# A change to a kernel

A Trainium2 kernel in raw Bass. Each change is traced through the code before it is run; then its result is given, and at the end why.

## The inputs

From the reference program:

~~~python
D_MODEL = 1024
BATCH = 1
SEQ = 512
DEPTH = 2
GRID_W = 64
CTX_LEN = 256
HEAD_DIM = 64
NA_HEADS = 4
NA_WIN_R = 8
NA_WIN_C = 16
NA_QCB = 16
NA_BAND = 32
FNET_GROUPS = 4
FNET_GROUP_DIM = 64
SWA_HEADS = 4
SWA_KV_HEADS = 2
SWA_WINDOW = 128
SWA_BLOCK = 128
HGRN_HEADS = 4
HGRN_DK = 64
HGRN_DV = 64
HGRN_CHUNK = 64
ROPE_THETA = 10000.0
EPS = 1e-6
W_A = NA_HEADS * HEAD_DIM
W_B = FNET_GROUPS * FNET_GROUP_DIM
W_C = SWA_HEADS * HEAD_DIM
W_C_KV = SWA_KV_HEADS * HEAD_DIM
W_DK = HGRN_HEADS * HGRN_DK
W_DV = HGRN_HEADS * HGRN_DV
D_MIX = W_A + W_B + W_C + W_DV
IN_SPLITS = (W_A, W_A, W_A, W_B, W_C, W_C_KV, W_C_KV, W_DK, W_DK, W_DK, W_DV, W_DV)
D_IN = sum(IN_SPLITS)
D_FF = -(-8 * D_MODEL // (3 * 256)) * 256
kernel_name = "hybrid_natten_fnet_swa_hgrn2_dit"
F32 = jnp.float32
_drawn_inputs = setup_inputs
def setup_inputs(seed: int = 0) -> dict:
    key = jax.random.key(seed)
    ks = jax.random.split(key, 20)
    nrm = lambda k, shape, s: jax.random.normal(k, shape, F32) * s
    return {
        'x': nrm(ks[0], (BATCH, SEQ, D_MODEL), 1.0),
        'c': nrm(ks[1], (BATCH, D_MODEL), 1.0),
        'ctx': nrm(ks[2], (BATCH, CTX_LEN, D_MODEL), 1.0),
        'c_ctx': nrm(ks[3], (D_MODEL,), 1.0),
        'w_ada': nrm(ks[4], (DEPTH, D_MODEL, 6 * D_MODEL), 0.5 * D_MODEL ** -0.5),
        'b_ada': nrm(ks[5], (DEPTH, 6 * D_MODEL), 0.02),
        'g_pre_mix': 1.0 + nrm(ks[6], (DEPTH, D_MODEL), 0.1),
        'g_post_mix': 1.0 + nrm(ks[7], (DEPTH, D_MODEL), 0.1),
        'g_pre_ffn': 1.0 + nrm(ks[8], (DEPTH, D_MODEL), 0.1),
        'g_post_ffn': 1.0 + nrm(ks[9], (DEPTH, D_MODEL), 0.1),
        'w_in': nrm(ks[10], (DEPTH, D_MODEL, D_IN), D_MODEL ** -0.5),
        'w_out': nrm(ks[11], (DEPTH, D_MIX, D_MODEL), D_MIX ** -0.5),
        'na_rpb': nrm(ks[12], (DEPTH, NA_HEADS, 2 * NA_WIN_R - 1, 2 * NA_WIN_C - 1), 0.2),
        'w_fnet': nrm(ks[13], (DEPTH, W_B, W_B), W_B ** -0.5),
        'swa_sink': nrm(ks[14], (DEPTH, SWA_HEADS), 1.0),
        'hgrn_lb_logits': nrm(ks[15], (2, DEPTH, W_DK), 1.0),
        'hgrn_norm_g': 1.0 + nrm(ks[16], (DEPTH, W_DV), 0.1),
        'w_ffn_in': nrm(ks[17], (DEPTH, D_MODEL, 2 * D_FF), D_MODEL ** -0.5),
        'w_ffn_out': nrm(ks[18], (DEPTH, D_FF, D_MODEL), D_FF ** -0.5),
    }
def setup_inputs(seed=0):
    import zlib
    import numpy as np
    out = dict(_drawn_inputs(seed))
    spreads = {}
    factors = {'na_rpb': 8.0, 'swa_sink': 8.0, 'hgrn_lb_logits': 3.341}
    for name, (base, spread) in spreads.items():
        noise = np.random.default_rng([zlib.crc32(name.encode()), seed]).standard_normal(out[name].shape)
        drawn = base * np.exp(spread * noise) if base else spread * noise
        out[name] = __import__('jax').numpy.asarray(drawn.astype(out[name].dtype))
    for name, factor in factors.items():
        out[name] = (out[name] * factor).astype(out[name].dtype)
    return out
~~~

## The kernel

This version passes the check below. Parts that the changes do not touch are left out, as marked.

~~~python
from contextlib import ExitStack
import numpy as np
import concourse.bass as bass
from concourse import mybir
from concourse.alu_op_type import AluOpType as ALU
ACT = mybir.ActivationFunctionType
AX_X = mybir.AxisListType.X
F32 = mybir.dt.float32
F32R = mybir.dt.float32r
U8 = mybir.dt.uint8
P = 128
D = 1024
NC = D // P
LAT, CTX = 512, 256
TOK = LAT + CTX
DEPTH = 2
DFF = 2816
GRID_W, ROWS = 64, LAT // 64
HD = 64
EPS = 1e-6
NEG = -1e30
SCALE = HD ** -0.5
KA, VA, KS, VS, FF, FB, IV, QA, UB, QS, QD, GD = 0, 2, 4, 5, 6, 8, 10, 12, 14, 16, 18, 20
N_PROJ, N_PROJ_CTX = 22, 12
FFN_CHUNKS = (8, 8, 6)
RING = 3
# ... lines 27 to 31 left out
RPB_W = 64
RPB_PAD = 16
BAND = 32
BAND0 = (0, 8, 24, 32)
LEVELS = 7
KEYS = 640
# ... lines 38 to 41 left out
    at = {"proj": g}
# ... lines 43 to 54 left out
def backwards(ap):
    dims = [list(d) for d in ap.ap]
    step, n = dims[-1]
    return bass.AP(ap.tensor, ap.offset + step * (n - 1), dims[:-1] + [[-step, n]])
# ... lines 59 to 64 left out
def attention_plan(kind, layer):
    return [(True, t) for t in range(4)] + ([(False, t) for t in range(2)] if layer < DEPTH - 1 else [])
def hybrid_kernel(nc, xT, cvec, wstream, adaT, badaT, gT, rpb, wf, sink, lbT, hgT, dftL, dftC, dftD, rotm,
                  rope, swamask, namask, lvmask, sqc, out):
    with ExitStack() as ctx:
        def sem(name):
            return ctx.enter_context(nc.semaphore(name))
# ... lines 72 to 76 left out
        def at(name, shape, dt, base, off=0):
            return nc.alloc_sbuf_tensor_at(name, shape, dt, offset=base + off)
        CH = TOK * 4
        r_x, r_h, r_big, r_f = region(NC * CH), region(2 * NC * CH), region(N_PROJ * CH), region(NC * CH)
# ... lines 81 to 86 left out
        u_t = at("u_t", [P, N_PROJ, TOK], F32, r_big)
# ... lines 88 to 93 left out
        f_t = at("f_t", [P, NC, TOK], F32, r_f)
# ... lines 95 to 101 left out
        def small(name, shape, dt=F32):
            n = int(np.prod(shape[1:])) * (4 if dt == F32 else 1)
            small_top[0] += (n + 31) // 32 * 32
            assert small_top[0] <= 5700
            return at(name, shape, dt, r_sm, small_top[0] - (n + 31) // 32 * 32)
        consts = small("consts", [P, 3, P])
        ones, ident, blockones = consts[:, 0], consts[:, 1], consts[:, 2]
# ... lines 109 to 116 left out
        eps_c = small("eps_c", [P, 1])
        sinks = small("sinks", [P, DEPTH, 4])
        sink8 = small("sink8", [P, DEPTH, 4])
        lbc = small("lbc", [P, 2, DEPTH, 2])
        lb = small("lb", [P, 2, 2])
# ... lines 122 to 154 stand in the diff
        hkt = [at(f"hkt{p}", [P, 2, TOK], F32, *a) for p, a in enumerate(((r_h, 36864), (r_big, (UB - 1) * CH)))]
        hd = [at(f"hd{p}", [P, 2, TOK // 2], F32, r_h, 43008 + 3072 * p) for p in range(2)]
        hms = at("hms", [P, TOK], F32, r_h, 43008)
        hs = [at(f"hs{p}", [P, TOK], F32, r_f, (6 + p) * CH) for p in range(2)]
        hq = [at(f"hq{p}", [P, 2, TOK], F32, r_big, 2 * p * CH) for p in range(2)]
        hv = [at(f"hv{p}", [P, 6, P], F32, r_big, (KS + p) * CH) for p in range(2)]
        ho = [at(f"ho{p}", [P, TOK], F32, r_big, b * CH) for p, b in enumerate((UB + 1, QA))]
        hst = [at(f"hst{p}", [P, 2, 6, P], F32, *a) for p, a in enumerate(((r_big, QS * CH), (r_h, 6144)))]
# ... lines 163 to 171 stand in the diff
        bank_free = [sem(f"block_bank_free{u}") for u in range(2)]
        hid_hi_done, hid_lo_done = sem("hid_hi_done"), sem("hid_lo_done")
        ada_ld = [sem(f"ada_loaded{u}") for u in range(2)]
        ada_done, ada_copied = sem("ada_products_done"), sem("ada_copied")
        x_ld = [sem(f"x_loaded{k}") for k in range(2)]
        s_in, s_cin, s_cb = sem("inputs_loaded"), sem("c_loaded"), sem("c_activated")
        s_out = sem("output_stored")
        consts_done = sem("small_consts_done")
        dve_chain, act_chain, pool_chain = sem("dve_chain"), sem("act_chain"), sem("pool_chain")
        sq_sum = sem("squares_summed")
        ada_0_ld = [sem(f"ada_first_loaded{k}") for k in range(ADA_FIRST)]
        ada_0_done = sem("ada_first_done")
        sq_ready, sq_used = sem("squares_ready"), sem("squares_used")
        rstd_ready = sem("rstd_ready")
        scaled = sem("scaled_ready")
        hhi_ready, hlo_ready = sem("h_hi_ready"), sem("h_lo_ready")
        x_upd, pn_m = sem("x_updated"), sem("post_norm_scaled")
        mix_done = sem("mixer_done")
        fn_ld, fn_a, fn_abe = sem("fnet_loaded"), sem("fnet_channels"), sem("fnet_channels_copied")
        fn_t, fn_te, fn_o = sem("fnet_tokens"), sem("fnet_tokens_copied"), sem("fnet_out")
        at_ld, rope_ld = sem("swa_masks_loaded"), sem("rope_tables_loaded")
# ... lines 193 to 202 stand in the diff
        hg_ld, hg_gate, hg_mc = sem("hgrn_masks_loaded"), sem("hgrn_gates"), sem("hgrn_masks_converted")
        hg_f = sem("hgrn_gates_bounded")
        def by_pair(name):
            return [sem(f"{name}{p}") for p in range(2)]
# ... lines 207 to 215 left out
        TP = [tile_counts(l) for l in range(DEPTH)]
        full = [l < DEPTH - 1 for l in range(DEPTH)]
        width = [TOK if f else LAT for f in full]
        MIXERS = 4
        phases = [(kind, l) for l in range(DEPTH) for kind in ("na", "swa")]
        unit0, tile0 = {}, {}
        nu = nt = 0
# ... lines 223 to 229 stand in the diff
            return ha[p][:, 0, off:off + 1], TOK
        def facing(rows, m, blocks):
            step, n = rows.ap[1]
            return bass.AP(rows.tensor, rows.offset, [list(rows.ap[0]), [step + m, 2], [2 * m, blocks], [1, m]])
        def decay_across(p, i, off, blocks, back):
            a, rows = totals(p, i, off)
# ... lines 236 to 239 left out
        LEVEL_AT = [0, 0] + [TOK - (TOK >> i) for i in range(1, LEVELS)]
# ... lines 241 to 243 left out
        def _(sp):
            for v in range(2):
                sp.dma_start(c_b[:, v], bass.AP(cvec.tensor, v * D, [[0, P], [1, D]])).then_inc(s_cin, 16)
# ... lines 247 to 287 left out
        def _(pool):
# ... lines 289 to 294 left out
            def link(ins):
                chain[0] += 1
                ins.then_inc(pool_chain, 1)
                pool.wait_ge(pool_chain, chain[0])
# ... lines 299 to 309 left out
            for k in range(2):
                half = xT.rearrange("(k c p) t -> k p c t", k=2, p=P)[k]
                pool.dma_start(x[:, NC // 2 * k:NC // 2 * (k + 1)], half).then_inc(x_ld[k], 16)
            pool.dma_start(bada[:], badaT).then_inc(s_in, 16)
            pool.dma_start(gcol[:], gT).then_inc(s_in, 16)
            pool.dma_start(sinks[:], bass.AP(sink.tensor, 0, [[0, P], [4, DEPTH], [1, 4]])).then_inc(s_in, 16)
# ... lines 316 to 319 left out
            for l in range(DEPTH):
# ... lines 321 to 323 left out
                    pool.wait_ge(ada_0_done, 4 * ADA_FIRST)
                pool.dma_start(fn_d[:], dftD).then_inc(fn_ld, 16)
                pool.dma_start(fn_l[:], dftL).then_inc(fn_ld, 16)
                pool.dma_start(fn_c[:], dftC).then_inc(fn_ld, 16)
# ... lines 328 to 365 stand in the diff
                    for i in range(N_OUT // 2):
                        ada_loads(12 + i, 1)
                        squares(tp["wout"], 2 * i, 2, T)
# ... lines 369 to 373 left out
        def _(act):
            chain = [0]
            def link(ins):
                chain[0] += 1
                ins.then_inc(act_chain, 1)
                act.wait_ge(act_chain, chain[0])
# ... lines 380 to 414 left out
            def inverse_root(T):
                act.wait_ge(sq_used, nsq[0])
                link(act.activation(lnms[:, 0:T], ps[2][:, 0:T], ACT.Ln, bias=eps_c[:, 0:1], scale=1.0 / D))
                act.activation(rstd[:, 0:T], lnms[:, 0:T], ACT.Exp, scale=-0.5).then_inc(rstd_ready, 1)
            def late_mean_square(T):
                act.activation(lnms[:, 0:T], f_t[:, NC - 1, 0:T], ACT.Square).then_inc(sq_ready, 1)
                nsq[0] += 1
                inverse_root(T)
            def pre_norm(T, ready):
                mean_square(x, T, ready)
                for c in range(NC):
                    for lo, hi, v in STREAMS[:2 if T == TOK else 1]:
                        act.wait_ge(scaled, nn[0] + 1)
                        nn[0] += 1
                        act.activation(h_hi[:, c, lo:hi], tmp[:, c % 2, lo:hi], ACT.Identity,
                                       bias=col_sh[:, c, v:v + 1]).then_inc(hhi_ready, 1)
# ... lines 431 to 460 stand in the diff
            act.activation(c_b[:].rearrange("p v d -> p (v d)"), c_b[:].rearrange("p v d -> p (v d)"),
                           ACT.Silu).then_inc(s_cb, 1)
            for u in range(2):
                act.wait_ge(raw_ld[u], 16)
                act.activation(w_hi[:, u].rearrange("p c n -> p (c n)"), raw[:, u], ACT.Copy).then_inc(w_hi_done, 1)
            for l in range(DEPTH):
                tp, T = TP[l], width[l]
                if l == 0:
# ... lines 469 to 472 left out
                    act.activation(lbt[:], lbt[:], ACT.Exp).then_inc(consts_done, 1)
# ... lines 474 to 548 left out
        def _(pe):
# ... lines 550 to 590 left out
            def fourier(l):
# ... lines 592 to 594 left out
                for j in range(T // P):
                    if j >= 2:
                        pe.wait_ge(fn_abe, done + j - 1)
                    for b in range(2):
                        mm = pe.matmul(ps[j % 2][:, 256 * b:256 * b + 256], u_t[:, UB + b, P * j:P * j + P],
# ... lines 600 to 602 left out
                for b in range(2):
                    for lo, hi, m, tab in ((0, LAT, 4, fn_l), (LAT, TOK, 2, fn_c))[:2 if T == TOK else 1]:
                        for j in range(m):
                            for part in range(2):
                                mm = pe.matmul(ps[b][:, lo:hi],
                                               fn_ab[:, lo // P + j, 256 * b + P * part:256 * b + P * part + P],
                                               tab[:, j, part], start=j + part == 0, stop=j == m - 1 and part == 1)
                    mm.then_inc(fn_t, 1)
                pe.wait_ge(fn_te, 2 * (l + 1))
                for n in range(2):
                    for lo, hi, _ in STREAMS[:2 if T == TOK else 1]:
                        for b in range(2):
                            mm = pe.matmul(ps[2 + n][:, lo:hi], fn_w[:, b, P * n:P * n + P], fn_f[:, b, lo:hi],
                                           start=b == 0, stop=b == 1)
                    mm.then_inc(fn_o, 1)
# ... lines 618 to 693 stand in the diff
                    for j in range(6):
                        mm = pe.transpose(ps[2][:, P * j:P * j + P], u_t[:, VS, P * j:P * j + P], ident)
                    mm.then_inc(at_pre, 1)
                    pe.wait_ge(rope_ld, 32 * (l + 1))
                    for n, blk in enumerate((KS, QS, QS + 1)):
                        if n >= 2:
                            pe.wait_ge(rope_d, 3 * l + n - 1)
# ... lines 701 to 711 stand in the diff
                        transposes(s - 2)
                    if s >= 3:
                        pv(s - 3)
            def level_products(p, i, T):
                m = 1 << i
                bank = ps[2 * p + i % 2]
                for c in range(T // P):
                    for g in range(2):
                        k0 = P * c + 64 * g
                        for j in range(2):
                            r = slice(64 * j, 64 * j + 64)
                            dst = bank[64 * g:64 * g + 64, 512 * j + 64 * c:512 * j + 64 * c + 64]
                            if i == LEVELS - 1:
                                q = hq[p][r, 1 - g, P * c + 64 - 64 * g:P * c + 128 - 64 * g]
                            else:
                                q = hq[p][r, 0, k0:k0 + 64]
                                q = bass.AP(q.tensor, q.offset, [list(q.ap[0]), [2 * m, 32 // m], [TOK + m, 2], [1, m]])
                                dst = dst.rearrange("p (n two m) -> p n two m", two=2, m=m)
                            mm = pe.matmul(dst, hs[p][r, k0:k0 + 64], q, start=True, stop=True)
                return mm
            def hgrn(l):
                T = width[l]
                pe.wait_ge(mix_done, MIXERS * l + 3)
                for p in range(2):
                    for c in range(6):
                        mm = pe.transpose(ps[2 * p][:, P * c:P * c + P], u_t[:, IV + p, P * c:P * c + P], ident)
# ... lines 738 to 828 left out
        def _(dve):
            chain = [0]
            def link(ins):
                chain[0] += 1
                ins.then_inc(dve_chain, 1)
                dve.wait_ge(dve_chain, chain[0])
# ... lines 835 to 908 left out
            def post_norm(l, gt, g, T):
# ... lines 910 to 914 left out
                for c in range(NC + 1):
                    if c < NC:
                        for lo, hi, v in st:
                            dve.scalar_tensor_tensor(f_t[:, c, lo:hi], f_t[:, c, lo:hi], col_gg[:, c, v:v + 1],
                                                     rstd[:, lo:hi], ALU.mult, ALU.mult).then_inc(pn_m, 1)
                    if c:
                        dve.wait_ge(pn_m, nm[0] + c * len(st))
                        dve.tensor_tensor(x[:, c - 1, 0:T], x[:, c - 1, 0:T], f_t[:, c - 1, 0:T], ALU.add)\
                           .then_inc(x_upd, 1)
                nm[0] += NC * len(st)
                nx[0] += NC
                dve.wait_ge(x_upd, nx[0])
# ... lines 927 to 938 stand in the diff
                        m = na_m[:, cb].unsqueeze(1).to_broadcast([P, ROWS, BAND])
                        r = na_r[:, cb % 2].rearrange("p (r h c) -> p r h c", r=ROWS, h=4)[:, :, h]
                        ins = dve.scalar_tensor_tensor(v, r, 1.0 / SCALE, m, ALU.mult, ALU.add)
# ... lines 942 to 984 stand in the diff
                        src = src.rearrange("p (b r c) -> p b r c", r=ROWS, c=16)
                    else:
                        o = P * i if lat else LAT + P * i
                        dst = dst[:, :, o:o + P]
                        src = src.rearrange("p (b t) -> p b t", b=2)
                    dve.tensor_copy(dst, src).then_inc(at_o, 1)
                if kind == "na":
# ... lines 992 to 1029 stand in the diff
                T = width[l]
                nch = T // P
                dve.wait_ge(mix_done, MIXERS * l + 3)
                dve.wait_ge(hg_ld, 16 * (l + 1))
# ... lines 1034 to 1042 left out
                for p in range(2):
# ... lines 1044 to 1050 left out
                    for d in range(2):
                        ins = dve.tensor_tensor(hq[p][:, 1 - d, 0:T], u_t[:, QD + p, 0:T],
# ... lines 1053 to 1097 left out
                for d in (1, 0):
                    for p in range(2):
                        dve.wait_ge(hg_ds[p], 2 * l + 2 - d)
                        for j, c in enumerate(ORDER[d][:5]):
# ... lines 1102 to 1104 left out
                            else:
                                at0 = chunk_decay + c
# ... lines 1107 to 1109 left out
                for p in range(2):
                    dve.wait_ge(hg_rs[p], l + 1)
                    link(dve.scalar_tensor_tensor(hatt[p][:, 0, 0:T], ps[2 * p][:, 0:T], hgain[:, l, p:p + 1],
                                                  hkt[p][:, 1, 0:T], ALU.mult, ALU.mult))
# ... lines 1114 to 1120 stand in the diff
                ins.then_inc(consts_done, 1)
                dve.wait_ge(consts_done, 3)
                link(dve.tensor_tensor(lb1[:], lbt[:, 0], lbt[:, 1], ALU.add))
                link(dve.reciprocal(lb1[:], lb1[:]))
# ... lines 1125 to 1185 left out
ORDER = ((4, 5, 0, 1, 2, 3), (5, 4, 3, 2, 1, 0))
# ... lines 1187 to 1191 left out
    tiles = []
    swa = np.r_[0:64, 128:192, 64:128, 192:256] + 8 * P
# ... lines 1194 to 1216 left out
    first = d % 32 < 16
# ... lines 1218 to 1222 left out
    swa = np.zeros((P, 3, 640), f)
    for kind in range(3):
        rel = np.arange(384) - P * kind - d[:, None]
        swa[:, kind, :384] = np.where(np.abs(rel) <= 128, 0, NEG)
    na = np.zeros((P, 4, BAND), f)
    for cb in range(4):
# ... lines 1229 to 1269 left out
~~~

## The check

Each version is built for the chip and then run in the instruction-level simulator with its race detector on. The run must end, and the outputs must be finite and agree with the reference within bounds. A version can fail by a data race, a semaphore race, a deadlock, NaN or inf, wrong values, a read of memory that it has not written, or a refusal by the build. The simulator fills memory that was never written with NaN and refuses most reads of bytes that still belong to an earlier tile. The race detector takes semaphore waits and drains, with what follows from them, as order. Queue order serves between TensorE's matmuls and transposes, except in the row-tile case below; on another engine it does not order a compute instruction's write after an earlier compute instruction's read, whatever the distance. It also counts as data races, when nothing orders them, two engines on one PSUM bank and 32-partition quadrant, reads included; two matmuls from different row tiles of one tiling mode into one bank and quadrant; and two Pool instructions in which different Q7 cores both read or both write the same 16 partitions, the cores being counted from each operand's start partition. A wait on an engine's compute instruction covers its earlier compute instructions. Most reads of SBUF or PSUM bytes last written under another tensor's name are refused, padding included.

## Change 1, to the kernel above

~~~diff
--- before.py
+++ after.py
@@ -122,33 +122,30 @@
         lb1 = small("lb1", [P, 2, 2])
         lbt = small("lbt", [P, 2, 2, 2])
         hgain = small("hgain", [P, DEPTH, 2])
-        mx = small("mx", [P, 2])
-        nb = small("nb", [P, 4])
-        sums = small("sums", [P, 4])
-        rinv = small("rinv", [P, 1])
+        mx = small("mx", [P, 2, 2])
+        nb = small("nb", [P, 3, 2])
+        sums = small("sums", [P, 3, 2])
+        rinv = small("rinv", [P, 3, 2])
         fn_l = at("fn_l", [P, 4, 2, LAT], F32, r_f)
         fn_c = at("fn_c", [P, 2, 2, CTX], F32, r_f, 16384)
         fn_d = at("fn_d", [P, 2 * P], F32, r_f, 20480)
         fn_w = at("fn_w", [P, 2, 2 * P], F32, r_f, 21504)
         fn_ab = at("fn_ab", [P, 6, 4 * P], F32, r_h)
         fn_f = at("fn_f", [P, 2, TOK], F32, r_h, 12288)
-        s_sb = at("s_sb", [P, 4, 656], F32, r_h)
-        p_sb = at("p_sb", [P, 3, 656], F32, r_h, 10496)
-        pt_sb = at("pt_sb", [P, 2, 640], F32, r_h, 18368)
-        na_b = at("na_b", [P, 9, 256], F32, r_h, 23488)
-        na_v = at("na_v", [P, 2, 2, 256], F32, r_h, 32704)
-        na_vc = at("na_vc", [P, 2, 256], F32, r_h, 36800)
-        na_m = at("na_m", [P, 4, BAND], F32, r_h, 38848)
-        na_r = at("na_r", [P, 2, 1024], F32, r_h, 39360)
-        na_q = at("na_q", [P, 2, 2, 2, P], F32, r_f, 4 * CH)
-        na_qc = at("na_qc", [P, 2, 2, CTX], F32, r_f, 4 * CH + 4096)
-        na_vs = at("na_vs", [P, 2, 2, 256], F32, r_f, 6 * CH + 2048)
-        qz = at("qz", [P, 2, 2, TOK], F32, r_big)
-        sw_m = at("sw_m", [P, 3, 640], F32, r_h, 23488)
-        sw_v = at("sw_v", [P, 6, P], F32, r_h, 31168)
+        s_sb = at("s_sb", [P, 3, 2, 656], F32, r_h)
+        pt_sb = at("pt_sb", [P, 2, 2 * KEYS], F32, r_h, 15744)
+        na_b = at("na_b", [P, 9, 256], F32, r_h, 25984)
+        na_v = at("na_v", [P, 2, 2, 256], F32, r_h, 35200)
+        na_m = at("na_m", [P, 4, BAND], F32, r_h, 39296)
+        na_r = at("na_r", [P, 2, 1024], F32, r_h, 39808)
+        na_q = at("na_q", [P, 2, 2, P], F32, r_f, 4 * CH)
+        na_vs = at("na_vs", [P, 2, 2, 256], F32, r_f, 4 * CH + 2048)
+        na_vc = at("na_vc", [P, 2, 256], F32, r_f, 6 * CH)
+        sw_m = at("sw_m", [P, 3, 640], F32, r_h, 25984)
+        sw_v = at("sw_v", [P, 6, P], F32, r_h, 33664)
+        sw_t = at("sw_t", [P, 2, LAT], F32, r_h, 36736)
         sw_cs = at("sw_cs", [P, 2, LAT], F32, r_big, 16 * CH - 4608)
         sw_r = at("sw_r", [P, P], F32, r_big, 16 * CH - 512)
-        sw_t = at("sw_t", [P, 2, LAT], F32, r_h, 38848)
         hk = [at(f"hk{p}", [P, 2, TOK], F32, r_h, 6144 * p) for p in range(2)]
         ha = [at(f"ha{p}", [P, 2, TOK], F32, r_h, 12288 + 6144 * p) for p in range(2)]
         hatt = [at(f"hatt{p}", [P, 2, TOK], F32, r_h, 24576 + 6144 * p) for p in range(2)]
@@ -163,9 +160,12 @@
         hmask = at("hmask", [P, LEVELS - 1, HD], U8, r_big, QS * CH)
         ident64 = at("ident64", [P, HD], F32, r_big, QS * CH + 6 * P * 4)
         hmask_f = at("hmask_f", [P, 2 * LEVELS, P], F32, r_big, QA * CH)
-        ps = [ctx.enter_context(nc.psum_tensor(f"ps{i}", [P, 1024], F32)) for i in range(4)]
-        ps_out = [ps[3][:, 0:512], ps[3][:, 512:1024]]
-        ps_v = ps[2][:, 512:1024]
+        psum = ctx.enter_context(nc.psum_tensor("psum", [P, 4096], F32))
+        ps = [psum[:, 1024 * i:1024 * i + 1024] for i in range(4)]
+        pt_ps = psum[:, 2048:2048 + 2 * KEYS]
+        ps_out = [psum[:, 3328:3584], psum[:, 3584:3840]]
+        ps_v = psum[:, 3072:3328]
+        ps_v = bass.AP(ps_v.tensor, ps_v.offset, [list(ps_v.ap[0]), [768, 2], [1, 256]])
         raw_ld = [sem(f"raw_loaded{u}") for u in range(RING)]
         w_hi_done, w_lo_done = sem("w_hi_done"), sem("w_lo_done")
         blk_done = sem("block_product_done")
@@ -193,10 +193,10 @@
         na_ld = [sem(f"na_bias_loaded{u}") for u in range(2)]
         na_mask = sem("na_mask_loaded")
         na_bias, na_st = sem("na_bias_ready"), sem("na_block_staged")
-        sw_st = sem("swa_queries_staged")
         at_pre, at_pre_c = sem("attention_v_transposed"), sem("attention_v_copied")
         rope_p, rope_d = sem("rope_rotated"), sem("rope_done")
-        at_s, at_n, at_p = sem("scores"), sem("score_max"), sem("probs")
+        at_s, at_m, at_n, at_p = sem("scores"), sem("score_max"), sem("score_max_negated"), sem("probs")
+        at_r, at_k = sem("prob_sums_inverted"), sem("sink_column_restored")
         at_t, at_tc, at_pv = sem("probs_transposed"), sem("probs_t_copied"), sem("pv_done")
         at_q, at_o = sem("probs_scaled"), sem("attention_out_copied")
         nv_t, nv_c = sem("na_v_transposed"), sem("na_v_copied")
@@ -223,7 +223,21 @@
         for ph in phases:
             unit0[ph], tile0[ph] = nu, nt
             tiles = attention_plan(*ph)
-            nu, nt = nu + 4 * len(tiles), nt + len(tiles)
+            nu, nt = nu + 2 * len(tiles), nt + len(tiles)
+        def heads(kind, r):
+            if kind == "na":
+                return [(2 * r + j, QA + r, r, j) for j in range(2)]
+            return [(2 * j + (r ^ j), QS + (r ^ j), j, r ^ j) for j in range(2)]
+        def local_keys(kind):
+            return 384 if kind == "swa" else 256
+        def key_count(kind, tile):
+            return local_keys(kind) * tile[0] + CTX
+        def score_columns(kind, s, tile):
+            if kind == "na":
+                return [1024 * (s % 2) + 512 * j + 256 - 256 * tile[0] for j in range(2)]
+            if tile[0]:
+                return [1024 * j + 128 for j in range(2)]
+            return [1024 * j + 768 - 256 * (s % 2) for j in range(2)]
         def totals(p, i, off):
             if i == 0:
                 return u_t[:, FF + p, 0:1], 2 * TOK
@@ -328,38 +342,38 @@
                 pool.dma_start(fn_w[:], wf[l]).then_inc(fn_ld, 16)
                 if l == 0:
                     ada_loads(1, 11)
-                pool.wait_ge(mix_done, MIXERS * l + 1)
-                for z in (na_q[64:128, :, :, 0], na_q[0:64, :, :, 1], na_qc[64:128, :, 0], na_qc[0:64, :, 1]):
-                    ins = pool.memset(z, 0.0)
-                ins.then_inc(na_st, 1)
-                for cb in range(4):
+                def stage(cb):
                     if cb >= 2:
-                        pool.wait_ge(at_s, unit0["na", l] + 4 * (cb - 1))
-                    pool.wait_ge(na_st, 5 * l + cb + 1)
-                    for p in range(2):
-                        v = u_t[:, VA + p, 0:LAT].rearrange("p (r c) -> p r c", c=GRID_W)
-                        ins = pool.tensor_copy(na_vs[:, cb % 2, p].rearrange("p (r c) -> p r c", c=BAND),
+                        pool.wait_ge(at_s, unit0["na", l] + 2 * (cb - 1))
+                    for r in range(2):
+                        v = u_t[:, VA + r, 0:LAT].rearrange("p (r c) -> p r c", c=GRID_W)
+                        ins = pool.tensor_copy(na_vs[:, cb % 2, r].rearrange("p (r c) -> p r c", c=BAND),
                                                v[:, :, BAND0[cb]:BAND0[cb] + BAND])
                     link(ins)
-                    for p in range(2):
-                        q = u_t[:, QA + p, 0:LAT].rearrange("p (r c) -> p r c", c=GRID_W)
-                        for h in range(2):
-                            a = slice(64 * h, 64 * h + 64)
-                            ins = pool.tensor_copy(na_q[a, cb % 2, p, h].rearrange("p (r c) -> p r c", c=16),
-                                                   backwards(q[a, :, 16 * cb:16 * cb + 16]))
-                    if full[l] and cb == 3:
-                        for h in range(2):
-                            a = slice(64 * h, 64 * h + 64)
-                            ins = pool.tensor_copy(na_qc[a, :, h], u_t[a, QA:QA + 2, LAT:TOK])
+                    for r in range(2):
+                        q = u_t[:, QA + r, 0:LAT].rearrange("p (r c) -> p r c", c=GRID_W)
+                        ins = pool.tensor_copy(na_q[:, cb % 2, r].rearrange("p (r c) -> p r c", c=16),
+                                               backwards(q[:, :, 16 * cb:16 * cb + 16]))
                     ins.then_inc(na_st, 1)
-                pool.wait_ge(mix_done, MIXERS * l + 2)
-                pool.memset(qz[64:128, :, 0], 0.0)
-                ins = pool.memset(qz[0:64, :, 1], 0.0)
-                if full[l]:
-                    for h in range(2):
-                        a = slice(64 * h, 64 * h + 64)
-                        ins = pool.tensor_copy(qz[a, :, h, LAT:TOK], u_t[a, QS:QS + 2, LAT:TOK])
-                ins.then_inc(sw_st, 1)
+                def normalise(kind, s):
+                    tile, u = attention_plan(kind, l)[s // 2], unit0[kind, l] + s
+                    n = key_count(kind, tile)
+                    pool.wait_ge(at_r, u + 1)
+                    if kind == "swa":
+                        a = (s + 1) % 2
+                        pool.tensor_copy(s_sb[:, s % 3, :, KEYS], sink8[:, l, a:4 - a:3 - 2 * a]).then_inc(at_k, 1)
+                    for j in range(2):
+                        p = s_sb[:, s % 3, j, KEYS - n:KEYS]
+                        pool.tensor_scalar(p, p, rinv[:, s % 3, j:j + 1], None, ALU.mult).then_inc(at_q, 1)
+                pool.wait_ge(mix_done, MIXERS * l + 1)
+                stage(0)
+                stage(1)
+                for s in range(2 * len(attention_plan("na", l))):
+                    normalise("na", s)
+                    if s % 2 == 1 and s // 2 < 2:
+                        stage(s // 2 + 2)
+                for s in range(2 * len(attention_plan("swa", l))):
+                    normalise("swa", s)
                 pool.wait_ge(mix_done, MIXERS * l + 4)
                 tp, T = TP[l], width[l]
                 if l == 0:
@@ -431,30 +445,27 @@
             def attention(kind, l):
                 tiles = attention_plan(kind, l)
                 u0 = unit0[kind, l]
-                U = 4 * len(tiles)
-                if kind == "swa":
-                    act.wait_ge(mix_done, MIXERS * l + 2)
-                else:
-                    act.wait_ge(mix_done, MIXERS * l + 1)
+                U = 2 * len(tiles)
+                k0 = sum(2 * len(attention_plan("swa", m)) for m in range(l))
+                act.wait_ge(mix_done, MIXERS * l + (1 if kind == "na" else 2))
                 for s in range(U + 2):
                     if s >= 2:
                         v = s - 2
-                        n = (384 if kind == "swa" else 256) * tiles[v // 4][0] + 256
+                        n = key_count(kind, tiles[v // 2])
                         act.wait_ge(at_t, u0 + v + 1)
                         if u0 + v >= 2:
                             act.wait_ge(at_pv, u0 + v - 1)
-                        act.activation(pt_sb[:, v % 2, 0:n], ps[2][:, 0:n], ACT.Copy).then_inc(at_tc, 1)
+                        act.activation(pt_sb[:, v % 2, 0:2 * n], pt_ps[:, 0:2 * n], ACT.Copy).then_inc(at_tc, 1)
                     if s < U:
-                        n = (384 if kind == "swa" else 256) * tiles[s // 4][0] + 256
+                        n = key_count(kind, tiles[s // 2])
                         last = KEYS + (kind == "swa")
                         act.wait_ge(at_n, u0 + s + 1)
-                        if u0 + s >= 3:
-                            act.wait_ge(at_t, u0 + s - 2)
-                        if u0 + s >= 4:
-                            act.wait_ge(at_q, u0 + s - 3)
-                        act.activation(p_sb[:, s % 3, KEYS - n:last], s_sb[:, s % 4, KEYS - n:last], ACT.Exp,
-                                       bias=nb[:, s % 4:s % 4 + 1], scale=SCALE,
-                                       accum_out=sums[:, s % 4:s % 4 + 1]).then_inc(at_p, 1)
+                        if kind == "swa" and s >= 3:
+                            act.wait_ge(at_k, k0 + s - 2)
+                        for j in range(2):
+                            p = s_sb[:, s % 3, j, KEYS - n:last]
+                            act.activation(p, p, ACT.Exp, bias=nb[:, s % 3, j:j + 1], scale=SCALE,
+                                           accum_out=sums[:, s % 3, j:j + 1]).then_inc(at_p, 1)
             for u in range(2):
                 act.sem_inc(bank_free[u], 1)
             act.wait_ge(s_cin, 32)
@@ -618,76 +629,77 @@
             def attention(kind, l):
                 tiles = attention_plan(kind, l)
                 u0, t0 = unit0[kind, l], tile0[kind, l]
-                U = 4 * len(tiles)
-                L = 384 if kind == "swa" else 256
-                def queries(t, h):
-                    lat, i = tiles[t]
-                    if kind == "na":
-                        return na_q[:, i % 2, h // 2, h % 2] if lat else na_qc[:, h // 2, h % 2, P * i:P * i + P]
-                    o = P * i if lat else LAT + P * i
-                    return qz[:, h % 2, h // 2, o:o + P]
+                U = 2 * len(tiles)
+                L = local_keys(kind)
                 def scores(s):
-                    t, h = s // 4, s % 4
-                    lat, i = tiles[t]
-                    bank = ps[s % 2]
-                    if u0 + s >= 2:
-                        pe.wait_ge(at_n, u0 + s - 1)
-                    kb = KA + h // 2 if kind == "na" else KS
-                    if lat:
-                        if kind == "na":
-                            keys = u_t[:, kb, 0:LAT].rearrange("p (r c) -> p r c", c=GRID_W)
-                            keys = keys[:, :, BAND0[i]:BAND0[i] + BAND]
-                            dst = bank[:, 256:512].rearrange("p (r c) -> p r c", c=BAND)
-                        else:
-                            first = P * min(max(i - 1, 0), 1)
-                            keys = u_t[:, kb, first:first + L]
-                            dst = bank[:, 512 - L:512]
-                        pe.matmul(dst, queries(t, h), keys, start=True, stop=True)
-                    pe.matmul(bank[:, 512:768], queries(t, h), u_t[:, kb, LAT:TOK],
-                              start=True, stop=True).then_inc(at_s, 1)
+                    lat, i = tiles[s // 2]
+                    same_columns_before = s - 1 if kind == "swa" and lat else s - 2
+                    if same_columns_before >= 0:
+                        pe.wait_ge(at_m, 2 * (u0 + same_columns_before) + 2)
+                    at0 = score_columns(kind, s, tiles[s // 2])
+                    pair = heads(kind, s % 2)
+                    for local in range(lat, -1, -1):
+                        for j, (h, blk, _, _) in enumerate(pair):
+                            rows = slice(64 * j, 64 * j + 64)
+                            kb = KA + s % 2 if kind == "na" else KS
+                            q = u_t[rows, blk, P * i:P * i + P] if lat else u_t[rows, blk, LAT + P * i:LAT + P * i + P]
+                            if kind == "na" and lat:
+                                q = na_q[rows, i % 2, s % 2]
+                            if not local:
+                                at1 = at0[j] + L * lat
+                                dst, keys = psum[:, at1:at1 + CTX], u_t[rows, kb, LAT:TOK]
+                            elif kind == "na":
+                                dst = psum[:, at0[j]:at0[j] + L].rearrange("p (r c) -> p r c", c=BAND)
+                                keys = u_t[rows, kb, 0:LAT].rearrange("p (r c) -> p r c", c=GRID_W)
+                                keys = keys[:, :, BAND0[i]:BAND0[i] + BAND]
+                            else:
+                                first = P * min(max(i - 1, 0), 1)
+                                dst, keys = psum[:, at0[j]:at0[j] + L], u_t[rows, kb, first:first + L]
+                            mm = pe.matmul(dst, q, keys, start=True, stop=True)
+                    mm.then_inc(at_s, 1)
                 def transposes(v):
-                    n = L * tiles[v // 4][0] + 256
-                    pe.wait_ge(at_q, u0 + v + 1)
+                    n = key_count(kind, tiles[v // 2])
                     if u0 + v >= 1:
                         pe.wait_ge(at_tc, u0 + v)
-                    for j in range(n // P):
-                        o = KEYS - n + P * j
-                        mm = pe.transpose(ps[2][:, P * j:P * j + P], p_sb[:, v % 3, o:o + P], ident)
+                    for j in range(2):
+                        pe.wait_ge(at_q, 2 * (u0 + v) + j + 1)
+                        for c in range(n // P):
+                            o = KEYS - n + P * c
+                            mm = pe.transpose(pt_ps[:, n * j + P * c:n * j + P * c + P], s_sb[:, v % 3, j, o:o + P], ident)
                     mm.then_inc(at_t, 1)
                 def pv(v):
-                    t, h = v // 4, v % 4
+                    t, r = v // 2, v % 2
                     lat, i = tiles[t]
-                    n = L * lat + 256
+                    n = key_count(kind, tiles[t])
                     pe.wait_ge(at_tc, u0 + v + 1)
-                    if h == 0 and t0 + t >= 2:
+                    if r == 0 and t0 + t >= 2:
                         pe.wait_ge(at_o, t0 + t - 1)
-                    if kind == "na" and h == 0:
+                    if kind == "na" and r == 0:
                         pe.wait_ge(nv_c, 5 * l + (i + 2 if lat else 1))
-                    a = 64 * (h % 2)
-                    dst = ps_out[(t0 + t) % 2][a:a + 64, P * (h // 2):P * (h // 2) + P]
-                    for j in range(n // P):
-                        local = j < L // P and lat
-                        if kind == "na":
-                            val = (na_v[:, i % 2, j] if local else na_vc[:, j - L // P * lat])[:, HD * h:HD * h + HD]
-                        else:
-                            row = min(max(i - 1, 0), 1) + j if local else 4 + j - L // P * lat
-                            val = sw_v[:, row, HD * (h // 2):HD * (h // 2) + HD]
-                        mm = pe.matmul(dst, val, pt_sb[:, v % 2, P * j:P * j + P], start=j == 0,
-                                       stop=j == n // P - 1, skip_group_check=True)
+                    for c in range(n // P):
+                        local = c < L // P and lat
+                        for j, (h, _, blk, half) in enumerate(heads(kind, r)):
+                            dst = ps_out[(t0 + t) % 2][64 * half:64 * half + 64, P * blk:P * blk + P]
+                            if kind == "na":
+                                val = (na_v[:, i % 2, c] if local else na_vc[:, c - L // P * lat])[:, HD * h:HD * h + HD]
+                            else:
+                                row = min(max(i - 1, 0), 1) + c if local else 4 + c - L // P * lat
+                                val = sw_v[:, row, HD * j:HD * j + HD]
+                            mm = pe.matmul(dst, val, pt_sb[:, v % 2, n * j + P * c:n * j + P * c + P], start=c == 0,
+                                           stop=c == n // P - 1, skip_group_check=True)
                     mm.then_inc(at_pv, 1)
                 def band_v(i):
-                    pe.wait_ge(na_st, 5 * l + i + 2)
+                    pe.wait_ge(na_st, 4 * l + i + 1)
                     pe.wait_ge(nv_c, 5 * l + i + 1)
                     for j in range(2):
                         for p in range(2):
-                            mm = pe.transpose(ps_v[:, 256 * j + P * p:256 * j + P * p + P],
-                                              na_vs[:, i % 2, p, P * j:P * j + P], ident)
+                            mm = pe.transpose(ps_v[:, j, P * p:P * p + P], na_vs[:, i % 2, p, P * j:P * j + P], ident)
                     mm.then_inc(nv_t, 1)
                 pe.wait_ge(mix_done, MIXERS * l + (1 if kind == "na" else 2))
                 if kind == "na":
                     for j in range(2):
                         for p in range(2):
-                            mm = pe.transpose(ps_v[:, 256 * j + P * p:256 * j + P * p + P],
+                            mm = pe.transpose(ps_v[:, j, P * p:P * p + P],
                                               u_t[:, VA + p, LAT + P * j:LAT + P * j + P], ident)
                     mm.then_inc(nv_t, 1)
                 else:
@@ -701,11 +713,10 @@
                         pe.matmul(ps[n % 2][:, 0:LAT], sw_r[:], u_t[:, blk, 0:LAT], start=True, stop=True)\
                           .then_inc(rope_p, 1)
                     pe.wait_ge(rope_d, 3 * l + 3)
-                    pe.wait_ge(sw_st, l + 1)
                     pe.wait_ge(at_pre_c, l + 1)
                 for s in range(U + 3):
-                    if kind == "na" and s % 4 == 0 and s // 4 < 4:
-                        band_v(s // 4)
+                    if kind == "na" and s % 2 == 0 and s // 2 < 4:
+                        band_v(s // 2)
                     if s < U:
                         scores(s)
                     if 2 <= s < U + 2:
@@ -927,12 +938,11 @@
             def attention(kind, l):
                 tiles = attention_plan(kind, l)
                 u0, t0 = unit0[kind, l], tile0[kind, l]
-                U = 4 * len(tiles)
-                L = 384 if kind == "swa" else 256
+                U = 2 * len(tiles)
                 f0 = 0 if kind == "na" else 4
                 def band_bias(cb):
                     if cb >= 2:
-                        dve.wait_ge(at_n, u0 + 4 * (cb - 1))
+                        dve.wait_ge(at_m, 2 * (u0 + 2 * (cb - 1)))
                     dve.wait_ge(na_ld[cb % 2], 16 * ROWS * (2 * l + cb // 2 + 1))
                     for h in range(4):
                         v = na_b[:, 4 * (cb % 2) + h].rearrange("p (r c) -> p r c", c=BAND)
@@ -942,43 +952,38 @@
                     ins.then_inc(na_bias, 1)
                     dve.wait_ge(na_bias, 4 * l + cb + 1)
                 def score_max(s):
-                    t, h = s // 4, s % 4
-                    lat, i = tiles[t]
-                    n = L * lat + 256
+                    lat, i = tiles[s // 2]
+                    n = key_count(kind, tiles[s // 2])
                     dve.wait_ge(at_s, u0 + s + 1)
-                    if u0 + s >= 4:
-                        dve.wait_ge(at_p, u0 + s - 3)
-                    if u0 + s >= 2:
-                        dve.wait_ge(at_n, u0 + s - 1)
-                    dst, src = s_sb[:, s % 4, KEYS - n:KEYS], ps[s % 2][:, 768 - n:768]
-                    if kind == "swa":
-                        bias = sw_m[:, (0, 1, 1, 2)[i], :] if lat else sw_m[:, 0, 384:640]
-                    elif lat:
-                        first = 4 * (i % 2) + h
-                        bias = na_b[:, first:9:8 - first, :]
-                        dst, src = (a.rearrange("p (k c) -> p k c", k=2) for a in (dst, src))
+                    if s >= 3:
+                        dve.wait_ge(at_t, u0 + s - 2)
+                    for j, (h, _, _, _) in enumerate(heads(kind, s % 2)):
+                        at0 = score_columns(kind, s, tiles[s // 2])[j]
+                        dst, src = s_sb[:, s % 3, j, KEYS - n:KEYS], psum[:, at0:at0 + n]
+                        if kind == "swa":
+                            bias = sw_m[:, (0, 1, 1, 2)[i], :] if lat else sw_m[:, 0, 384:640]
+                        elif lat:
+                            first = 4 * (i % 2) + h
+                            bias = na_b[:, first:9:8 - first, :]
+                            dst, src = (a.rearrange("p (k c) -> p k c", k=2) for a in (dst, src))
+                        else:
+                            bias = na_b[:, 8, :]
+                        dve.tensor_tensor_reduce(dst, src, bias, 1.0, -3e38, ALU.add, ALU.max,
+                                                 mx[:, s % 2, j:j + 1]).then_inc(at_m, 1)
+                    dve.wait_ge(at_m, 2 * (u0 + s) + 2)
+                    if kind == "na":
+                        dve.tensor_scalar(nb[:, s % 3], mx[:, s % 2], -SCALE, None, ALU.mult).then_inc(at_n, 1)
                     else:
-                        bias = na_b[:, 8, :]
-                    link(dve.tensor_tensor_reduce(dst, src, bias, 1.0, -3e38, ALU.add, ALU.max,
-                                                  mx[:, s % 2:s % 2 + 1]))
-                    if kind == "na":
-                        dve.tensor_scalar(nb[:, h:h + 1], mx[:, s % 2:s % 2 + 1], -SCALE, None, ALU.mult)\
-                           .then_inc(at_n, 1)
-                    else:
-                        dve.tensor_scalar(nb[:, h:h + 1], mx[:, s % 2:s % 2 + 1], sink8[:, l, h:h + 1],
-                                          -SCALE, ALU.max, ALU.mult).then_inc(at_n, 1)
-                def normalise(v):
-                    n = L * tiles[v // 4][0] + 256
-                    dve.wait_ge(at_p, u0 + v + 1)
-                    if u0 + v:
-                        dve.wait_ge(at_q, u0 + v)
-                    link(dve.reciprocal(rinv[:], sums[:, v % 4:v % 4 + 1]))
-                    p = p_sb[:, v % 3, KEYS - n:KEYS]
-                    dve.tensor_scalar(p, p, rinv[:], None, ALU.mult).then_inc(at_q, 1)
+                        a = s % 2
+                        dve.scalar_tensor_tensor(nb[:, s % 3], mx[:, s % 2], -SCALE, sinks[:, l, a:4 - a:3 - 2 * a],
+                                                 ALU.mult, ALU.min).then_inc(at_n, 1)
+                def invert_sums(v):
+                    dve.wait_ge(at_p, 2 * (u0 + v) + 2)
+                    dve.reciprocal(rinv[:, v % 3], sums[:, v % 3]).then_inc(at_r, 1)
                 def out_copy(t):
                     lat, i = tiles[t]
-                    dve.wait_ge(at_pv, u0 + 4 * t + 4)
-                    src, dst = ps_out[(t0 + t) % 2][:, 0:2 * P], f_t[:, f0:f0 + 2, :]
+                    dve.wait_ge(at_pv, u0 + 2 * t + 2)
+                    src, dst = ps_out[(t0 + t) % 2], f_t[:, f0:f0 + 2, :]
                     if kind == "na" and lat:
                         dst = dst[:, :, 0:LAT].rearrange("p b (r c) -> p b r c", c=GRID_W)
                         dst = backwards(dst[:, :, :, 16 * i:16 * i + 16])
@@ -992,38 +997,38 @@
                     dve.wait_ge(mix_done, MIXERS * l + 1)
                     dve.memset(na_b[:, 8], 0.0)
                     dve.wait_ge(nv_t, 5 * l + 1)
-                    dve.tensor_copy(na_vc[:].rearrange("p j d -> p (j d)"), ps_v).then_inc(nv_c, 1)
+                    dve.tensor_copy(na_vc[:], ps_v).then_inc(nv_c, 1)
                     dve.wait_ge(na_mask, 16 * (l + 1))
                 else:
                     dve.wait_ge(at_pre, l + 1)
                     dve.tensor_copy(sw_v[:].rearrange("p j d -> p (j d)"), ps[2][:, 0:TOK]).then_inc(at_pre_c, 1)
                     dve.wait_ge(rope_ld, 32 * (l + 1))
-                    link(dve.tensor_copy(s_sb[:, :, KEYS:KEYS + 1], sink8[:, l].unsqueeze(2)))
+                    for k in range(3):
+                        a = k % 2
+                        ins = dve.tensor_copy(s_sb[:, k, :, KEYS], sink8[:, l, a:4 - a:3 - 2 * a])
+                    link(ins)
                     for n, blk in enumerate((KS, QS, QS + 1)):
                         dve.wait_ge(rope_p, 3 * l + n + 1)
                         if 3 * l + n:
                             dve.wait_ge(rope_d, 3 * l + n)
                         dve.tensor_tensor(sw_t[:, 0], ps[n % 2][:, 0:LAT], sw_cs[:, 1], ALU.mult)
                         link(dve.tensor_tensor(sw_t[:, 1], u_t[:, blk, 0:LAT], sw_cs[:, 0], ALU.mult))
-                        if n == 0:
-                            ins = dve.tensor_tensor(u_t[:, blk, 0:LAT], sw_t[:, 0], sw_t[:, 1], ALU.add)
-                        else:
-                            for h in range(2):
-                                a = slice(64 * h, 64 * h + 64)
-                                ins = dve.tensor_tensor(qz[a, n - 1, h, 0:LAT], sw_t[a, 0], sw_t[a, 1], ALU.add)
-                        ins.then_inc(rope_d, 1)
+                        dve.tensor_tensor(u_t[:, blk, 0:LAT], sw_t[:, 0], sw_t[:, 1], ALU.add).then_inc(rope_d, 1)
                     dve.wait_ge(at_ld, 16 * (l + 1))
                 for s in range(U + 3):
-                    if kind == "na" and s % 4 == 0 and s // 4 < 4:
-                        dve.wait_ge(nv_t, 5 * l + s // 4 + 2)
-                        dve.tensor_copy(na_v[:, s // 4 % 2].rearrange("p j d -> p (j d)"), ps_v).then_inc(nv_c, 1)
-                        band_bias(s // 4)
+                    if kind == "na" and s % 2 == 0 and s // 2 < 4:
+                        band_bias(s // 2)
                     if s < U:
                         score_max(s)
+                    if kind == "na" and s % 2 == 1 and s // 2 < 4:
+                        dve.wait_ge(nv_t, 5 * l + s // 2 + 2)
+                        if s >= 5:
+                            dve.wait_ge(at_pv, u0 + s - 3)
+                        dve.tensor_copy(na_v[:, s // 2 % 2], ps_v).then_inc(nv_c, 1)
                     if 1 <= s <= U:
-                        normalise(s - 1)
-                    if s >= 3 and (s - 3) % 4 == 3:
-                        out_copy((s - 3) // 4)
+                        invert_sums(s - 1)
+                    if s >= 3 and (s - 3) % 2 == 1:
+                        out_copy((s - 3) // 2)
                 dve.wait_ge(at_o, t0 + len(tiles))
                 dve.sem_inc(mix_done, 1)
             def hgrn(l):
@@ -1114,7 +1119,8 @@
                     link(dve.tensor_tensor(f_t[:, 6 + p, 0:T], hatt[p][:, 0, 0:T], u_t[:, GD + p, 0:T], ALU.mult))
                 dve.sem_inc(mix_done, 1)
             def gate_bounds():
-                dve.tensor_scalar(sink8[:], sinks[:], 1.0 / SCALE, None, ALU.mult)
+                link(dve.tensor_scalar(sink8[:], sinks[:], 1.0 / SCALE, None, ALU.mult))
+                dve.tensor_scalar(sinks[:], sinks[:], -1.0, None, ALU.mult)
                 link(dve.tensor_tensor(lb[:], lbc[:, :, 0], lbc[:, :, 1], ALU.max))
                 for j in range(2):
                     ins = dve.tensor_tensor(lbt[:, j], lbc[:, :, j], lb[:], ALU.subtract)
~~~

### Trace

Step 1, inventory in the diff's order.
- Small tiles: `mx`, `nb`, `sums`, `rinv` become per-pair. Each still rounds to 32 bytes (16, 24, 24, 24 against 8, 16, 16, 4), so there is no growth.
- Big tiles: `s_sb` is now [3,2,656], `p_sb`, `qz` and `na_qc` go, `pt_sb` holds two heads, and most of the other `na_*` and `sw_*` tiles move.
- PSUM: one tensor `psum` of 4096 columns, with `pt_ps`, `ps_out` and `ps_v` as views.
- Semaphores: `sw_st` goes; `at_m`, `at_r`, `at_k` arrive.
- Helpers: `heads`, `key_count`, `score_columns`; units per tile fall from 4 to 2.
- Pool: `stage` and `normalise`. ACT: in-place Exp on `s_sb` and a copy of 2n columns.
- PE: row-tiled scores, `transposes` into `pt_ps`, `pv` by pairs, `band_v` into the split `ps_v`.
- DVE: `score_max` counts `at_m`, `invert_sums`, later `na_v` copy, sink columns, rope into `u_t`.
- `gate_bounds`: `sinks` is negated after `sink8` is formed.

Step 2, space. `s_sb` is 3·2·656·4 = 15744, where `pt_sb` begins; it adds 10240 to reach 25984. `na_b` 9216 ends at 35200, `na_v` at 39296, `na_m` at 39808, `na_r` at 48000. `r_h` is 2·8·3072 = 49152, so it fits. `sw_m` ends at 33664, `sw_v` at 36736, `sw_t` at 40832. In `r_f`, `na_q` takes 2048, `na_vs` ends at 4·CH+6144 = 6·CH, and `na_vc` starts there. No overlap is found.

Step 3, sinks. Does the slice `a:4 - a:3 - 2 * a` match `heads`? For a=0 it gives 0 and 3; `heads("swa", 0)` gives h=0 and 2+1=3. For a=1 it gives 1 and 2, matching h=1 and 2+0=2. `nb` is min(-SCALE·mx, -sink), the negative of the larger term. Values agree. The `link` on `sink8` orders its read of `sinks` before the negation.

Step 4, buffer reuse. Is `s_sb[:, s % 3]` free when `score_max(s)` writes? It waits `at_t` ≥ u0+s-2, so transposes(s-3) ended, and those waited for both `at_q`. The same wait covers `rinv` and `nb`: Pool's scale precedes `at_q`, and ACT's Exp precedes `at_r`. `mx[:, s % 2]` was read by the `nb` instruction of s-2; the `at_m` wait inside s-1 covers it. The sink column is restored under `at_k`, which ACT awaits as k0+s-2. These close.

Step 5, PSUM banks of 512 columns.
- `pt_ps` is 2048:3328: banks 4, 5 and the first half of 6.
- `ps_out[0]` is 3328:3584, bank 6. `ps_out[1]` is 3584:3840, bank 7.
- `ps_v` starts at 3072 with step 768: 3072:3328 (bank 6) and 3840:4096 (bank 7).
So `ps_v` shares a bank with each `ps_out`. Formerly `ps_v` was bank 5 and the outputs were banks 6 and 7.

Step 6, "na" scores. A latent unit uses 1024·(s%2)+512j, a bank for each j and parity; s=0 has banks 0 and 1, s=1 banks 2 and 3. The wait on `at_m` for s-2 protects them. The two row tiles j=0 and 1 write different banks, so TensorE's row-tile exception is not met here.

Step 7, is the copy `dve.tensor_copy(na_v[:, s // 2 % 2], ps_v)` ordered against `pv`? Take l=0, u0=0.
- PE at s=2 issues band_v(1), giving `nv_t` 3. At s=3 it issues scores(3), transposes(1), pv(0).
- DVE at s=3 does score_max(3), waits `nv_t` ≥ 3, skips the `at_pv` wait because s < 5, and copies both halves of `ps_v`.
- pv(0) waits `at_tc` ≥ 1 and `nv_c` ≥ 2. The latter came from `na_vc` (1) and the copy at s=1 (2), not from the s=3 copy.
- transposes(1) waits `at_q` 3 and 4. Pool produces them after `at_r` ≥ 2, which DVE's invert_sums(1) raised at s=2, before this copy.
Could the opposite order hold, pv(0) before the copy? score_max(3) waits `at_s` ≥ 4, from scores(3), which PE issues before pv(0), and `at_t` ≥ 1, from transposes(0). DVE's own waits on `at_m` order it only with itself. Neither direction exists.

Step 8, do they share a bank? pv(0) has t=0 and t0=0, so it writes `ps_out[0]`, bank 6, partitions 0:64 and 64:128. The DVE copy reads 3072:3328, bank 6, on all partitions. The Trainium skill's PSUM page says two engines on one bank and quadrant collide even at disjoint columns. The shared bank is therefore an unordered pair.

Step 9, does the later wait help? At s=5, `dve.wait_ge(at_pv, u0 + s - 3)` asks for 2, so pv(1) is done. PE then has pv(2), needing `nv_c` ≥ 3 from the s=3 copy. pv(2) writes bank 7 while the copy reads 3840:4096, also bank 7. That wait protects `na_v` slot 0, not the banks. At s=7, pv(4) stands in the same position.

Step 10, `out_copy` against band_v. out_copy(0) at DVE s=4 precedes the s=5 copy, and band_v(3) waits `nv_c` ≥ 4 from that copy. band_v(2) is ahead of pv(1) on PE, whose `at_pv` out_copy(0) awaits. This pair is ordered, unlike step 7's.

Step 11, "swa". For a latent tile n=640, so ACT copies `pt_ps[:, 0:1280]`, ending in bank 6. Copy(v) waits transposes(v) and pv(v-2) only. PE issues pv(v-1) right after transposes(v), and of ACT's copies it waits only for copy(v-1). When `(t0 + t) % 2` is 0, pv(v-1) writes bank 6 beside ACT's read: a second unordered collision. Context units are a third: `1024 * j + 768 - 256 * (s % 2)` gives 768:1024 for s=8 and 512:768 for s=9, both bank 1, and scores(9) waits only for s-2, leaving score_max(8)'s read unordered.

Step 12, remaining places. `na_st` rises once per `stage`, four per layer, matching `4 * l + i + 1`. stage(2) follows normalise(1), whose `at_r` comes at DVE s=2; the wait for `at_s` ≥ 2 is met earlier, so no cycle appears. Pool touches SBUF only, so its operands are legal. Removing the `qz` zeroing removes its readers too, since scores now contract over 64 rows.

Step 13, weighing. Arithmetic, space and slot reuse hold. Three PSUM bank sharings lack order; the first met is layer 0 "na", with DVE's copy of `ps_v` against pv(0) in bank 6. The order is absent from the printed waits whatever the timing, so a data race report is forecast ahead of any value comparison. What could spare it is only an overlap test narrower than the stated bank rule.

Verdict before the run: it fails with a data race (chance of passing: 7 in 100).

### Result

The version failed with a data race.

~~~text
PsumBankConflict: PSUM bank conflict (core 0): DVE READ(psum) and the earlier PE WRITE(psum) both use PSUM bank 6, partitions 0-31, and nothing orders them: the earlier instruction is PE instruction #1167 and engine DVE is only synchronized with PE instructions through #1152.
Prior Instruction I-3890 :  PE Matmult out=[dt.float32@psum_set+3328:[[4096, 64], [1, 128]]] in=[dt.float32@pt_sb_96_set+384:[[2560, 128], [1, 128]], dt.float32@na_vc_103_set+256:[[512, 128], [1, 64]]] start_tensor_calc=False stop_tensor_calc=True tile_size=(128, 64) tile_position=(0, 0) 
Current Instruction I-13033 : DVE TensorCopy wait:S[na_v_transposed]>=3 out=[dt.float32@na_v_98_set+512:[[1024, 128], [1, 512]]] in=[dt.float32@psum_set+3072:[[4096, 128], [768, 2], [1, 256]]]  update:S[na_v_copied]++1
~~~

## Trying a fix

Steps 7 and 8 found it: bank 6 holds the prior PE write at 3328 (pv's `ps_out[0]`) and DVE's current read from 3072 (`ps_v`), unordered. `ps_v` gets bank 6, both outputs bank 7 under a stricter `at_o` wait; this and the widened `at_m` wait also mend step 11's sharings.

~~~diff
--- before.py
+++ after.py
@@ -164,7 +164,7 @@
         ps = [psum[:, 1024 * i:1024 * i + 1024] for i in range(4)]
         pt_ps = psum[:, 2048:2048 + 2 * KEYS]
-        ps_out = [psum[:, 3328:3584], psum[:, 3584:3840]]
-        ps_v = psum[:, 3072:3328]
-        ps_v = bass.AP(ps_v.tensor, ps_v.offset, [list(ps_v.ap[0]), [768, 2], [1, 256]])
+        ps_out = [psum[:, 3584:3840], psum[:, 3840:4096]]
+        ps_v = psum[:, 3072:3584]
+        ps_v = bass.AP(ps_v.tensor, ps_v.offset, [list(ps_v.ap[0]), [256, 2], [1, 256]])
         raw_ld = [sem(f"raw_loaded{u}") for u in range(RING)]
         w_hi_done, w_lo_done = sem("w_hi_done"), sem("w_lo_done")
@@ -634,5 +634,5 @@
                 def scores(s):
                     lat, i = tiles[s // 2]
-                    same_columns_before = s - 1 if kind == "swa" and lat else s - 2
+                    same_columns_before = s - 1 if kind == "swa" else s - 2
                     if same_columns_before >= 0:
                         pe.wait_ge(at_m, 2 * (u0 + same_columns_before) + 2)
@@ -673,6 +673,6 @@
                     n = key_count(kind, tiles[t])
                     pe.wait_ge(at_tc, u0 + v + 1)
-                    if r == 0 and t0 + t >= 2:
-                        pe.wait_ge(at_o, t0 + t - 1)
+                    if r == 0 and t0 + t >= 1:
+                        pe.wait_ge(at_o, t0 + t)
                     if kind == "na" and r == 0:
                         pe.wait_ge(nv_c, 5 * l + (i + 2 if lat else 1))
~~~

"na" uses banks 4 and 5 for `pt_ps`, 6 for `ps_v`, 7 for outputs; "swa" lets `pt_ps` reach bank 6 alone. The new wait puts pv(2t) behind out_copy(t-1), which DVE reaches at s=2t+2 while PE waits at s=2t+3, so no cycle appears. Context scores wait for score_max(s-1), whose inputs are already issued. The remaining risk is a second fault, above all in left-out lines. Chance of passing: 77 in 100.

The patched version passed the check.

The run confirms that the banks and waits as patched meet the check; the patched version was not run on a chip. It cures the fault, since `ps_v` no longer shares a bank with either output. It gives up the separate output banks, so the next tile's first pv waits for `out_copy`, and it gives up context scores issued ahead of the previous unit's `score_max`. The wait at a phase's first tile adds nothing to `mix_done`. The "swa" hunk was not tested alone.

## Why change 1 failed

The rule that decides the case is the checker's: two engines on one PSUM bank and one 32-partition quadrant need an order, reads included. The Trainium skill's PSUM page has the same rule, even for disjoint columns. It reports `PSUM_COLLISION` and mostly wrong data for colliding readers, so on a chip the copy could read wrong data if the two overlap (not run). Before the change, `ps_v` and each output had a bank of their own.

The trace in hindsight. Steps 7 and 8 decided it. The list of three in steps 11 and 13 is short: in "swa", scores(8) writes 768:1024 while score_max(7) reads 128:768, both in bank 1, and scores(8) waits only for unit 6; transposes(v), ending in bank 6, is also unordered against `out_copy` from `ps_out[0]`, and so is ACT's copy that ends in bank 6, since reads count. The message settles that the overlap test works by bank and quadrant, the doubt left in step 13.

The further faults of steps 9 and 11 follow from the code but were not reported. The patched version has none of them. ACT's copy ending in bank 6 no longer meets the outputs, and neither does transposes(v). Context units 8 and 9 still share bank 1, but in "swa" every unit's scores after the first now wait for the `score_max` of the unit just before. That orders this pair and also the scores(8) pair that the trace missed.

To carry over. When PSUM views are repacked, divide each view's column range, steps included, by 512. For every two accesses from different engines to one bank and one 32-partition quadrant, through one view or two, look for waits that order them, even where both are reads or the columns are disjoint.
